# A change to a kernel

A Trainium2 kernel in raw Bass. Each change is traced through the code before it is run; then its result is given, and at the end why.

## The inputs

From the reference program:

~~~python
D_MODEL = 2048
BATCH = 1
SEQ = 256
DEPTH = 1
CHUNK = 64
HEAD_DIM = 128
SWA_Q_HEADS = 8
SWA_KV_HEADS = 2
WINDOW = 128
WINDOW_CHUNKS = WINDOW // CHUNK
SB_HEADS = 8
SB_BLOCK = 128
DN_HEADS = 8
DN_CONV = 4
SWA_Q_W = SWA_Q_HEADS * HEAD_DIM
SWA_KV_W = SWA_KV_HEADS * HEAD_DIM
SB_W = SB_HEADS * HEAD_DIM
DN_W = DN_HEADS * HEAD_DIM
IN_WIDTHS = (SWA_Q_W, SWA_KV_W, SWA_KV_W,
             SB_W, SB_W, SB_W,
             3 * DN_W, DN_HEADS, DN_HEADS, DN_W,
             D_MODEL, D_MODEL, D_MODEL)
N_IN = sum(IN_WIDTHS)
N_GROUPS = 4
EXPERTS_PER_GROUP = 8
N_EXPERTS = N_GROUPS * EXPERTS_PER_GROUP
TOP_K = 2
D_EXPERT = 512
MOE_BLOCK = 128
PLE_DIM = 256
kernel_name = "hybrid_swa_stickbreak_gdn_hiermoe"
~~~

The reference program's inputs, by name, type and shape:

~~~text
x: float32 [1, 256, 2048]
p: float32 [1, 1, 256, 256]
mix_norm: float32 [1, 2048]
w_in: float32 [1, 2048, 14864]
swa_q_norm: float32 [1, 128]
swa_k_norm: float32 [1, 128]
swa_sinks: float32 [1, 8]
sb_q_norm: float32 [1, 128]
sb_k_norm: float32 [1, 128]
dn_conv: float32 [1, 4, 3072]
dn_a_log: float32 [1, 8]
dn_dt_bias: float32 [1, 8]
dn_out_norm: float32 [1, 128]
w_branch_a: float32 [1, 1024, 2048]
w_branch_b: float32 [1, 1024, 2048]
w_branch_c: float32 [1, 1024, 2048]
w_out: float32 [1, 2048, 2048]
ffn_norm: float32 [1, 2048]
w_group: float32 [1, 2048, 4]
b_group: float32 [1, 4]
w_router: float32 [1, 2048, 32]
b_router: float32 [1, 32]
w_e_gate: float32 [1, 32, 2048, 512]
w_e_up: float32 [1, 32, 2048, 512]
w_e_down: float32 [1, 32, 512, 2048]
ple_norm: float32 [1, 2048]
w_ple_gate: float32 [1, 2048, 2048]
w_ple_proj: float32 [1, 256, 2048]
~~~

## The kernel

This version passes the check below. Parts that the changes do not touch are left out, as marked.

~~~python
import concourse.bass as bass
from concourse import mybir
from contextlib import ExitStack
F32 = mybir.dt.float32
F32R = mybir.dt.float32r
I32 = mybir.dt.int32
ALU = mybir.AluOpType
ACT = mybir.ActivationFunctionType
AX = mybir.AxisListType
ds = bass.ds
P = 128
D = 2048
KT = D // P
S = 256
TT = S // P
CH = 64
NCH = S // CH
NH = 8
SWQ, SWK, SWV = 0, 1024, 1280
# ... lines 20 to 22 left out
N_IN = GATE + 3 * D
# ... lines 24 to 35 left out
PAIRS, PRO = 4, 4
# ... lines 37 to 49 left out
def hybrid_trunk(nc, x, p, mix_norm, w_in, swa_q_norm, swa_k_norm, swa_sinks, sb_q_norm, sb_k_norm, dn_conv,
                 dn_a_log, dn_dt_bias, dn_out_norm, w_branch_a, w_branch_b, w_branch_c, w_out, ffn_norm, w_group,
                 b_group, w_router, b_router, w_e_gate, w_e_up, w_e_down, ple_norm, w_ple_gate, w_ple_proj, out):
    ctx = ExitStack()
    with ctx:
        def sb(name, shape, dt=F32):
            return ctx.enter_context(nc.sbuf_tensor(name, shape, dt))
# ... lines 57 to 70 stand in the diff
            name = base.get(name, (name, 0))[0]
            if name not in sems:
                sems[name] = ctx.enter_context(nc.semaphore(name))
            return sems[name]
        def event(name, n):
            name, before = base.get(name, (name, 0))
            return sem(name), n + before
# ... lines 78 to 80 left out
        x_tok = sb("x_tok", [P, TT, D])
        xnT_at = -(-nc.sbuf_base // 32) * 32
        xnT = sb("xnT", [P, KT, S])
# ... lines 84 to 87 left out
        outs = mo[:, 4096:10240].rearrange("p (b h s) -> p b h s", b=3, h=NH)
        Gb = hp[:, 0:2048].rearrange("p (h s) -> p h s", h=NH)
        nBb = hp[:, 2048:4096].rearrange("p (h s) -> p h s", h=NH)
        slot = [ring[:, 2048 * s:2048 * s + 2048].rearrange("p (t n) -> p t n", t=KT) for s in range(8)]
# ... lines 92 to 99 left out
        sq_sb, r_sb, qk_sb, qk_dn, vt_sw, sq_dn, r_dn = (tmp(512) for _ in range(7))
        am, smx = tmp(384), tmp(384)
        r_sw = tmp(256)
        za, sp = tmp(384), tmp(384)
# ... lines 104 to 111 left out
        abw, abT = r_dn[:, 0:S], r_dn[:, S:2 * S]
        abw = abw.rearrange("p (t n) -> p t n", t=KT)
        v_sb = v_sb.rearrange("p (t n) -> p t n", t=TT)
        vt_sw = vt_sw.rearrange("p (g n) -> p g n", g=2)
# ... lines 116 to 124 left out
        rb = sb("rb", [P, 64])
        gains = sb("gains", [P, 8])
        ng, ngf, ngp, ngr = (sb(n, [P, KT]) for n in ("ng", "ngf", "ngp", "ngr"))
        rs2 = sb("rs2", [P, 8])
        convw = sb("convw", [P, 24, 4])
        epsb = sb("epsb", [P, 1])
        ident, ones, nones, negL, upper = (sb(n, [P, P]) for n in ("ident", "ones", "nones", "negL", "upper"))
# ... lines 132 to 162 left out
        dump = mo[:, 4096:6144]
        unit_slot = [ring[:, 2048 * i:2048 * i + 2048].rearrange("p (t n) -> p t n", t=4) for i in range(PAIRS)]
        xh = nc.alloc_sbuf_tensor_at("xh", [P, KT, S], F32R, offset=x_tok_at)
        xl = nc.alloc_sbuf_tensor_at("xl", [P, KT, S], F32R, offset=xnT_at)
        wh = [nc.alloc_sbuf_tensor_at(f"wh{p}", [P, KT, P], F32R, offset=ring_at + 8192 * (PAIRS + p)) for p in range(PAIRS)]
        wl = [nc.alloc_sbuf_tensor_at(f"wl{p}", [P, KT, P], F32R, offset=ring_at + 8192 * p) for p in range(PAIRS)]
        x3h = nc.alloc_sbuf_tensor_at("x3h", [P, KT, S], F32R, offset=mo_at + 4 * 4096)
        x3l = nc.alloc_sbuf_tensor_at("x3l", [P, KT, S], F32R, offset=xnT_at)
        plh = [nc.alloc_sbuf_tensor_at(f"plh{i}", [P, 8, 512], F32R, offset=o) for i, o in enumerate((hp_at, ring_at + 16384 * 2))]
        pll = [nc.alloc_sbuf_tensor_at(f"pll{i}", [P, 8, 512], F32R, offset=ring_at + 16384 * PL_PIECE[i]) for i in range(4)]
        abh, abl = (nc.alloc_sbuf_tensor_at(n, [P, KT, 16], F32R, offset=mo_at + 4 * o) for n, o in (("abh", 8192), ("abl", 8448)))
        uh, ul = ([w[:].rearrange("p t n -> p (t n)").rearrange("p (k n) -> p k n", k=4) for w in ws] for ws in (wh, wl))
        oh = nc.alloc_sbuf_tensor_at("oh", [P, 3, NH, S], F32R, offset=ring_at + 4 * 16384)
        ol = nc.alloc_sbuf_tensor_at("ol", [P, 3, NH, S], F32R, offset=mo_at + 4 * 4096)
        mh = nc.alloc_sbuf_tensor_at("mh", [P, KT, S], F32R, offset=mo_at)
        ml = nc.alloc_sbuf_tensor_at("ml", [P, KT, S], F32R, offset=hp_at)
# ... lines 179 to 181 left out
        m_flat += [xnT[:, :, :].rearrange("p t s -> p (t s)").rearrange("p (a n) -> p a n", a=1),
# ... lines 183 to 190 left out
        bank = [ctx.enter_context(nc.psum_tensor(f"bank{i}", [P, 512], F32)) for i in range(8)]
# ... lines 192 to 198 left out
        w_in_v = w_in.rearrange("a (t p) n -> p (a t) n", p=P)
# ... lines 200 to 206 left out
        out_v = out.rearrange("a (t p) n -> p (a t) n", p=P)
        def tile_cols(s, h):
            return (DNQ, DNK, DNV, SBV, SBQ, SBK, DNZ, SWQ)[s] + h * P
        ctx.enter_context(nc.allow_non_contiguous_dma(reason="small parameters by partition"))
# ... lines 211 to 219 stand in the diff
                     (rows[0:1, 24:28], b_group), (rows[0:1, 28:60], b_router),
                     (gains[:, 0:1], swa_q_norm.rearrange("a p -> p a")),
                     (gains[:, 1:2], swa_k_norm.rearrange("a p -> p a")),
                     (gains[:, 2:3], sb_q_norm.rearrange("a p -> p a")),
# ... lines 224 to 227 left out
                     (ngr[:], ffn_norm.rearrange("a (t p) -> p (a t)", p=P)),
                     (wr[:, :, 0:4], w_group.rearrange("a (t p) n -> p (a t) n", p=P)),
                     (wr[:, :, 4:36], w_router.rearrange("a (t p) n -> p (a t) n", p=P))]
            small += [(convw[:, :, j:j + 1], dn_conv[:, j, :].rearrange("a (c p) -> p c a", p=P)) for j in range(4)]
# ... lines 232 to 239 stand in the diff
            with sp.Fori(1, NH) as h:
                for s in range(8):
                    sp.wait_ge(*event("tile_mm", 8 * h + s + 1))
                    sp.dma_start(slot[s % PAIRS], w_in_v[:, :, ds(tile_cols(s, 1) + (h - 1) * P, P)])\
                        .then_inc(sem(f"full{s % PAIRS}"), 16)
            def unit_load(u):
                if u < PAIRS:
                    sp.wait_ge(*event("tile_mm", 8 * NH + u + 1))
                else:
                    sp.wait_ge(*event("unit_mm", u - PAIRS + 1))
# ... lines 250 to 252 left out
                else:
                    for i in range(12):
                        n, b = i // 3, i % 3
                        if u in gate_units(i):
                            k = 4 * (u - gate_units(i)[0])
                            of = w_in_v[:, k:k + 4, GATE + b * D + 512 * n:GATE + b * D + 512 * n + 512]
# ... lines 259 to 261 left out
                sp.dma_start(unit_slot[u % PAIRS], of).then_inc(sem(f"ufull{u % PAIRS}"), 16)
# ... lines 263 to 268 left out
            for u in range(NU):
                unit_load(u)
                if u == 74:
# ... lines 272 to 275 left out
                    sp.dma_start(x_tok[:], x.rearrange("a (t p) n -> p (a t) n", p=P)).then_inc(sem("x_in"), 16)
# ... lines 277 to 315 left out
            for n in range(4):
                for t in range(TT):
                    sp.wait_ge(*event("result", 2 * n + t + 1))
                    sp.dma_start(out_v[:, t, n * 512:n * 512 + 512], x_tok[:, t, n * 512:n * 512 + 512])\
# ... lines 320 to 322 left out
        def _(pool):
            sel_ = pool.affine_select
            pool.iota(ioi, pattern=[[1, NSLOT + WIN]], base=0, channel_multiplier=0)
            pool.memset(ident[:], 0.0)
            pool.memset(ones[:], 1.0)
# ... lines 328 to 331 left out
            pool.drain()
            pool.tensor_copy(iota[:], ioi).then_inc(sem("iota"), 1)
            sel_(out=ident[:], in_=ident[:], compare_op=ALU.not_equal, fill=1.0, base=0, pattern=[[-1, P]],
                 channel_multiplier=1).then_inc(sem("ident"), 1)
            sel_(out=negL[:], in_=nones[:], compare_op=ALU.is_ge, fill=0.0, base=0, pattern=[[-1, P]], channel_multiplier=1)
            sel_(out=upper[:], in_=ones[:], compare_op=ALU.is_gt, fill=0.0, base=0, pattern=[[1, P]], channel_multiplier=-1)
            for b in (0, 2):
                sel_(out=capsb[:, b, :], in_=capsb[:, b, :], compare_op=ALU.is_gt, fill=-BIG, base=0,
                     pattern=[[1, P]], channel_multiplier=-1)
            sel_(out=capdn, in_=capdn, compare_op=ALU.is_ge, fill=-BIG, base=0, pattern=[[1, P]], channel_multiplier=-1)
            sel_(out=nmask, in_=nones[:], compare_op=ALU.is_gt, fill=0.0, base=0, pattern=[[1, P]], channel_multiplier=-1)
            sel_(out=cumc, in_=ones[:], compare_op=ALU.is_ge, fill=0.0, base=0, pattern=[[1, P]], channel_multiplier=-1)
            sel_(out=sufc, in_=ones[:], compare_op=ALU.is_gt, fill=0.0, base=0, pattern=[[-1, P]], channel_multiplier=1)
            pool.drain()
            pool.memset(masksw[CH:P, 1, CH:P], -BIG)
            pool.drain()
            pool.memset(masksw[0:CH, 0, CH:P], -BIG)
            pool.memset(masksw[0:CH, 2, CH:P], -BIG)
            pool.drain()
            pool.memset(masksw[:, 1, 0:CH], -BIG)
            pool.tensor_scalar(desc[:, 0:NG], iota[:, 0:NG], -1.0, float(NG), ALU.mult, ALU.add)
            pool.tensor_scalar(desc[:, NG:NG + NE], iota[:, 0:NE], -1.0, float(NE), ALU.mult, ALU.add)
            pool.tensor_scalar(thr[:], iota[0:NE, 0:8], float(WIN), float(WIN), ALU.mult, ALU.add)
            pool.drain().then_inc(sem("consts"), 1)
# ... lines 356 to 367 stand in the diff
            pool.drain()
            pool.tensor_tensor(abl[:], abw, abh[:], ALU.subtract).then_inc(sem("ab_parts"), 1)
            def lo_pieces(p, t):
                pool.wait_ge(*event("w_hi", t + 1))
                for k in range(0, KT, 4):
                    i = pool.tensor_tensor(wl[p][:, k:k + 4, :], slot[p][:, k:k + 4, :], wh[p][:, k:k + 4, :], ALU.subtract)
                i.then_inc(sem("w_lo"), 1)
            for s in range(1, 8, 2):
                lo_pieces(s % PAIRS, s + PRO)
            with pool.Fori(1, NH) as h:
                for s in range(1, 8, 2):
                    lo_pieces(s % PAIRS, 8 * h + s + PRO)
            lo_pieces(1, 8 * NH + 1 + PRO)
        @block.tensor
        def _(pe):
            mm = pe.matmul
            pe.wait_ge(*event("ident", 1))
            def transposes(src, ready, evac, base):
                for i in range(8):
                    t, k = i // 4, 4 * (i % 4)
                    if i % 4 == 0:
                        pe.wait_ge(*event(ready, base // 4 + t + 1))
                    if i >= 4:
                        pe.wait_ge(*event(evac, base + i - 3))
                    for j in range(4):
                        m = pe.transpose(bank[2 + i % 4][:, j * P:j * P + P], src(t, k + j), ident[:])
                    m.then_inc(sem(evac + "_in"), 1)
            transposes(lambda t, k: x_n[:, t, k * P:k * P + P], "x_n", "xnT", 0)
            def tile(to, p, t, lo, part=0, parts=1, hold=None):
                steps = [(w_, x_, k) for w_, x_ in ((wh[p], xh), (wh[p], xl), (wl[p], xh)) for k in range(KT)]
                n = len(steps) // parts
                if part == 0:
                    pe.wait_ge(*event("w_hi", t + 1))
# ... lines 401 to 407 stand in the diff
                        hold()
                    m = mm(to, w_[:, k, :], x_[:, k, :], start=(i == 0), stop=(i == len(steps) - 1))
# ... lines 410 to 416 stand in the diff
            pe.wait_ge(*event("ab_parts", 1))
            for i, (w_, x_) in enumerate(((abh, xh), (abh, xl), (abl, xh))):
# ... lines 419 to 433 stand in the diff
            m.then_inc(sem("vT"), 1)
            def dense(h, q, hold=None):
# ... lines 436 to 442 stand in the diff
            def mix(m, n, dense):
                for q in range(4):
                    dense(q)
                pe.wait_ge(*event("sb_sq", n))
                mm(bank[5][:], ones[:], sq_sb, start=True, stop=True).then_inc(sem("sb_ss"), 1)
                for t in range(TT):
                    m_ = pe.transpose(bank[2][:, t * P:t * P + P], raw_v[:, t * P:t * P + P], ident[:])
                m_.then_inc(sem("sb_vT"), 1)
                dense(4)
                pe.wait_ge(*event("dn_sq", n))
                pe.wait_ge(*event("sb_rt", n))
                mm(bank[5][:], ones[:], sq_dn, start=True, stop=True).then_inc(sem("dn_ss"), 1)
                dense(5)
                pe.wait_ge(*event("dn_rt", n))
                pe.wait_ge(*event("sw_sq", n))
                mm(bank[5][:, 0:S], ones[:], sq_sw, start=True, stop=True).then_inc(sem("sw_ss"), 1)
                dense(6)
                dense(7)
# ... lines 461 to 465 left out
                dense(8)
                pe.wait_ge(*event("dn_qk", n))
                for t in range(TT):
                    pe.transpose(bank[6][:, t * P:t * P + P], qk_dn[:, S + t * P:S + t * P + P], ident[:])
                for t in range(TT):
                    m_ = pe.transpose(bank[6][:, S + t * P:S + t * P + P], cv[:, 2 * S + t * P:2 * S + t * P + P], ident[:])
# ... lines 472 to 479 left out
                dense(9)
# ... lines 481 to 500 left out
                for r in range(6):
                    dense(13 + r, lambda: (pe.wait_ge(*event("dn_round", 6 * n - 5 + r)),
# ... lines 503 to 530 left out
                dense(19, lambda: (pe.wait_ge(*event("dn_T", n)), pe.wait_ge(*event("dn_n21", n))))
                for t in range(TT):
                    mm(yt_psum[:, 0, t, :], n21[BLOCKS[1], t, :], inv[BLOCKS[1], t, CH:P], start=True, stop=True)
                for t in range(TT):
                    m_ = pe.transpose(yt_psum[:, 1, t, :], inv[BLOCKS[0], t, 0:CH], ident[0:CH, 0:CH])
                m_.then_inc(sem("dn_y"), 1)
                dense(20, lambda: pe.wait_ge(*event("dn_yt", n)))
# ... lines 538 to 540 left out
                dense(21)
# ... lines 542 to 545 left out
                dense(22)
                dense(23)
# ... lines 548 to 550 left out
                dense(24)
                dense(25)
# ... lines 553 to 557 left out
                dense(26)
                dense(27)
                pe.wait_ge(*event("dn_vn", 2 * n))
                mm(bank[4][:, P:S], vn[:, P:S], attnT[:, P:S], start=False, stop=True).then_inc(sem("dn_o"), 1)
                dense(28)
                dense(29)
                dense(30)
                dense(31)
# ... lines 566 to 581 stand in the diff
                    mm(bank[4 + i % 2][:], ones[:], (cv if i % 2 == 0 else ex)[:, 0:512], start=True, stop=True)\
                        .then_inc(sem("diag_mm"), 1)
            with pe.Fori(1, NH) as h:
                mix(h - 1, h, lambda q, hold=None: dense(h, q, hold))
            def unit(u, to, hi, lo, k0, first, last, a=0, b=24, hold=None):
                p = u % PAIRS
                steps = [(x_, w_, t, k) for x_, w_ in ((hi, uh), (lo, uh), (hi, ul)) for t in range(TT) for k in range(4)]
                if a == 0:
                    pe.wait_ge(*event("u_hi", u + 1))
# ... lines 591 to 597 stand in the diff
                        hold()
                    m = mm(to[t][:], x_(k0 + k, t), w_[p][:, k, :], start=(first and j < 8 and k == 0),
                           stop=(last and j >= 16 and k == 3))
                if b == 24:
                    m.then_inc(sem("unit_mm"), 1)
            tok = lambda t: slice(t * P, t * P + P)
            def gate_unit(i, j, a=0, b=24, hold=None):
                unit(gate_units(i)[j], bank[2 * (i % 2):2 * (i % 2) + 2], lambda k, t: xh[:, k, tok(t)],
                     lambda k, t: xl[:, k, tok(t)], 4 * j, j == 0, j == 3, a, b, hold)
            def first_gates(q, hold=None):
                if q == 0:
                    pe.wait_ge(*event("raw", 8 * NH))
                if q == FIRST:
                    pe.wait_ge(*event("sb_out", NH))
# ... lines 612 to 617 left out
            mix(NH - 1, NH, first_gates)
# ... lines 619 to 655 left out
            def part_logits(n):
# ... lines 657 to 660 left out
                if n == 2:
                    m.then_inc(sem("lT_mm"), 1)
# ... lines 663 to 681 left out
            for t in range(TT):
                pe.wait_ge(*event("x1T", 7 + t))
                logits = bank[7][:, t * 36:t * 36 + 36]
# ... lines 685 to 687 left out
            m.then_inc(sem("logits"), 1)
# ... lines 689 to 692 left out
            m.then_inc(sem("pT_mm"), 1)
# ... lines 694 to 699 left out
            mm(bank[6][0:NE, 128:256], O[:, 1, :], ones[:], start=False, stop=True).then_inc(sem("counts"), 1)
# ... lines 701 to 706 left out
            mm(bank[2][:, 64:96], nwb, ident[0:NE, 0:NE], start=True, stop=True).then_inc(sem("slots"), 1)
# ... lines 708 to 714 left out
            def window(v, gate_full, full, odd):
# ... lines 716 to 753 left out
                pe.transpose(bank[2][:, S:S + P], hh, ident[:]).then_inc(sem("hT_mm"), 1)
                pe.wait_ge(*event("hidT", v))
                for i in range(2):
                    pe.wait_ge(*event(f"mfull{4 + i}", full))
# ... lines 758 to 766 left out
            def expert(h, odd):
                e = 2 * h + odd
                gate_full, full = (h + 1) * 16, (e + 1) * 16
# ... lines 770 to 852 left out
        def bc(ap, shape):
            return ap.to_broadcast(shape)
        @block.scalar
        def _(act):
            def f(out, in_, func, **kw):
                return act.activation(out, in_, func, **kw)
            def load_exp_ln():
                act.add_instruction(mybir.InstLoadActFuncSet(act_func_set_id=EXP_LN_SET, name=nc.get_next_instruction_name(),
                                                             engine=mybir.EngineType.Activation))
            def inverse_root(to, of, scale):
                f(to, of, ACT.Ln, scale=scale, bias=epsb[:, 0:1])
# ... lines 864 to 901 stand in the diff
            f(gt[:, 5, :].rearrange("p (t h) -> p t h", t=TT), ab_psum[:, :, 8:16], ACT.Exp, scale=-1.0)
            act.drain()
            f(gt[:, 1, :], gt[:, 1, :], ACT.Exp, scale=-1.0)
            act.drain()
            f(gt[:, 1, :], gt[:, 1, :], ACT.Ln, bias=1.0).then_inc(sem("ab_sp"), 1)
            act.wait_ge(*event("gc_sb", 1))
            f(gt[:, 1, :], gt[:, 6, :], ACT.Exp)
            f(head[:, F_KD:F_KD + 2, :], gt[:, 7, :].rearrange("p (t h) -> p t h", t=TT), ACT.Exp)\
                .then_inc(sem("gc_exp"), 1)
            def decay_rows(i):
                act.wait_ge(*event("diag_mm", i + 1))
                t, hq = i // 4, (i // 2) % 2
                f(Gb[:, 4 * hq:4 * hq + 4, t * P:t * P + P], bank[4][:].rearrange("p (h n) -> p h n", h=4), ACT.Copy)
                act.drain().then_inc(sem("Gb"), 1)
            def evacuate(s, h):
                to = (raw_dn[:, 0, 3:], raw_dn[:, 1, 3:], raw_dn[:, 2, 3:], raw_v, raw_sb[:, 0, :], raw_sb[:, 1, :],
                      raw_z, raw_sw)[s]
                act.wait_ge(*event("tile_mm", 8 * h + s + PRO + 1))
                f(to, bank[s % 2][:, 0:S], ACT.Copy).then_inc(sem("raw"), 1)
            def mix(n, evac, hi, sigmoid_conv):
                act.drain()
                f(sq_sb, raw_sb[:, :, :].rearrange("p a s -> p (a s)"), ACT.Square).then_inc(sem("sb_sq"), 1)
                act.wait_ge(*event("dn_silu", n))
                f(sq_dn, cv[:, 0:2 * S], ACT.Square).then_inc(sem("dn_sq"), 1)
                f(sq_sw, raw_sw, ACT.Square).then_inc(sem("sw_sq"), 1)
                load_exp_ln()
                act.wait_ge(*event("sb_ss", n))
                inverse_root(r_sb, bank[5][:], 1.0 / P).then_inc(sem("sb_rt"), 1)
                evac(0)
                act.wait_ge(*event("head", n))
                act.wait_ge(*event("dn_ss", n))
                inverse_root(r_dn, bank[5][:], 1.0).then_inc(sem("dn_rt"), 1)
                hi(2)
                act.wait_ge(*event("sw_ss", n))
                inverse_root(r_sw, bank[5][:, 0:S], 1.0 / P).then_inc(sem("sw_rt"), 1)
                act.wait_ge(*event("sb_vT", n))
                f(v_sb, bank[2][:, 0:S].rearrange("p (t n) -> p t n", t=TT), ACT.Copy).then_inc(sem("sb_v"), 1)
                hi(3)
                evac(1)
                act.wait_ge(*event("sb_z", n))
                f(za, bank[3][:, 0:384], ACT.Abs)
                act.drain()
                f(za, za, ACT.Exp, scale=-1.0)
                act.drain()
# ... lines 946 to 966 left out
                f(pm[BLOCKS[1], :, :], nT_psum[BLOCKS[1], :, CH:P], ACT.Copy).then_inc(sem("dn_roundp"), 1)
                f(n21[BLOCKS[1], :, :], nT_psum[BLOCKS[1], :, 0:CH], ACT.Copy).then_inc(sem("dn_n21"), 1)
                act.wait_ge(*event("sw_prT", n))
                f(pT, bank[4][:, 0:384], ACT.Copy).then_inc(sem("sw_pT"), 1)
                hi(5)
                for r in range(5):
                    act.wait_ge(*event("dn_sqr", 6 * n - 5 + r))
                    f(pm, pm_psum, ACT.Copy).then_inc(sem("dn_roundp"), 1)
# ... lines 975 to 989 left out
                f(yt[0:CH, :, :, :], yt_psum, ACT.Copy).then_inc(sem("dn_yt"), 1)
                evac(4)
                act.wait_ge(*event("dn_w", n))
                f(nwT, bank[7][:, 0:P], ACT.Copy, scale=-1.0).then_inc(sem("dn_nw"), 1)
# ... lines 994 to 999 left out
                f(sq_dn[:, 0:S], bank[4][:, 0:S], ACT.Square).then_inc(sem("dn_osq"), 1)
# ... lines 1001 to 1003 left out
                inverse_root(r_dn[:, 0:S], bank[5][:, 0:S], 1.0 / P).then_inc(sem("dn_ort"), 1)
# ... lines 1005 to 1016 left out
            def unit_hi(u):
                act.wait_ge(*event(f"ufull{u % PAIRS}", 16 * (u // PAIRS + 1)))
                f(uh[u % PAIRS], unit_slot[u % PAIRS], ACT.Copy).then_inc(sem("u_hi"), 1)
# ... lines 1020 to 1030 left out
            def x1_squares(n):
                for t in range(TT):
                    act.wait_ge(*event("x1", 2 * n + t + 1))
                    f(ysb, x_tok[:, t, n * 512:n * 512 + 512], ACT.Square,
                      accum_out=sm[:, 4 * t + n:4 * t + n + 1])
                    act.drain()
            def o_hi(b):
                f(oh[:, b, :, :], outs[:, b, :, :], ACT.Copy).then_inc(sem("o_hi"), 1)
            mix(NH, lambda s: o_hi(s - 4) if s in (4, 5) else None, unit_hi, lambda: sig(0))
            unit_hi(10)
            act.wait_ge(*event("head", NH + 1))
# ... lines 1042 to 1053 left out
            act.wait_ge(*event("lT_mm", 1))
            f(lT, bank[6][0:NG + NE, 0:S], ACT.Copy).then_inc(sem("lT"), 1)
# ... lines 1056 to 1058 left out
            act.drain()
            inverse_root(rs2[:, 4:6], rs2[:, 0:2], 1.0 / D).then_inc(sem("x1_rms"), 1)
            act.drain()
            for t in range(TT):
                f(h_tok[:, t, :, :], x_tok[:, t, :].rearrange("p (c k) -> p k c", k=KT), ACT.Copy,
                  scale=rs2[:, 4 + t:5 + t]).then_inc(sem("h_tok"), 1)
# ... lines 1065 to 1068 left out
            act.drain().then_inc(sem("gexps"), 1)
            def window(v):
# ... lines 1071 to 1073 left out
                f(swT, bank[2][:, 0:S].rearrange("p (t n) -> p t n", t=TT), ACT.Copy).then_inc(sem("swT"), 1)
                act.wait_ge(*event("hT_mm", v))
                f(hT, bank[2][:, S:S + P], ACT.Copy).then_inc(sem("hidT"), 1)
                act.wait_ge(*event("y_mm", v))
                f(ysb, bank[3][:], ACT.Copy).then_inc(sem("y"), 1)
# ... lines 1079 to 1089 left out
            def ple_hi(q):
# ... lines 1091 to 1096 left out
                for k in range(4 * half, 4 * half + 4):
                    i = f(plh[u % 2][:, k, :], pl_slot[u % 4][:, k, :], ACT.Copy,
# ... lines 1099 to 1113 left out
            for t in range(TT):
                f(dump3, x_tok[:, t, :], ACT.Square, accum_out=rs2[:, t:t + 1])
                act.drain()
            inverse_root(rs2[:, 4:6], rs2[:, 0:2], 1.0 / D)
            act.drain()
            for q in range(4, 8):
                ple_hi(q)
            for n in range(4):
                for t in range(TT):
# ... lines 1123 to 1125 left out
                    f(pe_e[t], bank[ACC_BANK[n] + t][:], ACT.Sigmoid, scale=rs2[:, 4 + t:5 + t]).then_inc(sem("ple_sig"), 1)
# ... lines 1127 to 1129 left out
        def _(dve):
            tt, ts, stt = dve.tensor_tensor, dve.tensor_scalar, dve.scalar_tensor_tensor
            def nxt():
                dve.drain()
# ... lines 1134 to 1153 stand in the diff
            for part in range(3):
                c = F_CONV + 4 * part
                dve.tensor_copy(head[:, c:c + 4, :], convw[:, 8 * part:8 * part + 8, :].rearrange("p h j -> p j h"))
            ts(gains[:, 5:6], gains[:, 2:3], HS, None, ALU.mult)
            ts(gains[:, 6:7], gains[:, 0:1], HS, None, ALU.mult)
            dve.wait_ge(*event("rows_bc", 1))
            dve.tensor_copy(rb[:, 0:60], bank[6][:, 0:60]).then_inc(sem("rb"), 1)
            nxt()
            dve.tensor_copy(head[:, F_SINK, :], rb[:, 16:24])
            dve.wait_ge(*event("ksw_rt", 1))
            stt(kT_sw[:].rearrange("p g s -> p (g s)"), bank[0][:], gains[:, 1:2], r_sb, ALU.mult, ALU.mult)\
                .then_inc(sem("kT_sw"), 1)
            lo(0, 4)
            dve.wait_ge(*event("ab_tok", 1))
            tth = lambda a: a.rearrange("p (t h) -> p t h", t=TT)
            g_ = lambda i: tth(gt[:, i, :])
            tt(g_(0), ab_psum[:, :, 0:8], bc(rb[:, 0:8].unsqueeze(1), [P, TT, 8]), ALU.add).then_inc(sem("ab_v"), 1)
            dve.wait_ge(*event("ab_sp", 1))
# ... lines 1172 to 1174 left out
            stt(g_(4), g_(2), -1.0, bc(gt[:, 3, 0:8].unsqueeze(1), [P, TT, 8]), ALU.mult, ALU.mult).then_inc(sem("g"), 1)
            dve.reciprocal(head[:, F_BETA:F_BETA + 2, :], g_(5))
            dve.wait_ge(*event("gc", 1))
# ... lines 1178 to 1180 left out
            dve.wait_ge(*event("gc_exp", 1))
            tt(head[:, F_BEG:F_BEG + 2, :], g_(1), head[:, F_BETA:F_BETA + 2, :], ALU.mult)
            def diag(i):
                t, hq, kind = i // 4, (i // 2) % 2, i % 2
                src = g_(6) if kind == 0 else head[:, F_BETA:F_BETA + 2, :]
                tt((cv, ex)[i % 2][:, 0:512].rearrange("p (h n) -> p h n", h=4),
                   bc(ident[:].unsqueeze(1), [P, 4, P]), bc(src[:, t, 4 * hq:4 * hq + 4].unsqueeze(2), [P, 4, P]),
                   ALU.mult).then_inc(sem("diag"), 1)
            def neg_beta(i):
                t, hq = i // 4, (i // 2) % 2
                tt(nBb[:, 4 * hq:4 * hq + 4, t * P:t * P + P], bank[5][:].rearrange("p (h n) -> p h n", h=4),
                   bc(nmask.unsqueeze(1), [P, 4, P]), ALU.mult).then_inc(sem("diag_bc"), 1)
# ... lines 1193 to 1209 left out
            dve.wait_ge(*event("vt_sw", 1))
            dve.drain().then_inc(sem("head"), 1)
# ... lines 1212 to 1227 left out
            def mix(n, next_tap, next_silu, lo):
                one = ds(n - 1, 1)
                dve.drain()
# ... lines 1231 to 1252 left out
                tt(spd, spd, bc(upper[:].unsqueeze(1), [P, 2, P]), ALU.mult).then_inc(sem("sb_sp"), 1)
# ... lines 1254 to 1311 left out
                lo(8)
# ... lines 1313 to 1317 left out
                lo(9)
            dve.memset(inv[BLOCKS[1], :, 0:CH], 0.0)
            for j in range(4):
                tap(j, 1)
                if j == 1:
                    lo(2, 10)
            silu(1)
            lo(0, 12)
            with dve.Fori(1, NH) as h:
                mix(h, lambda j: tap(j, h + 1), lambda: silu(h + 1), lambda s: lo(s % PAIRS, 8 * h + s + PRO) if s % 2 == 0 else None)
            def unit_lo(u):
                dve.wait_ge(*event("u_hi", u + 1))
                tt(ul[u % PAIRS], unit_slot[u % PAIRS], uh[u % PAIRS], ALU.subtract).then_inc(sem("u_lo"), 1)
            def o_lo(b):
                dve.wait_ge(*event("o_hi", b + 1))
                tt(ol[:, b, :, :], outs[:, b, :, :], oh[:, b, :, :], ALU.subtract).then_inc(sem("o_lo"), 1)
            mix(NH, lambda j: None, lambda: o_lo(0), lambda s: (unit_lo(s), o_lo(1) if s == 8 else None))
# ... lines 1335 to 1348 left out
            def merged_lo(n):
                for t in range(TT):
                    dve.wait_ge(*event("mT_hi", 2 * n + t + 1))
                    tt(ml[:, 4 * n:4 * n + 4, t * P:t * P + P], bank[6 + t][:].rearrange("p (k n) -> p k n", k=4),
# ... lines 1353 to 1359 stand in the diff
            def x1_evac(n):
                for t in range(TT):
                    dve.wait_ge(*event("x1T_in", 2 * n + t + 1))
                    if n == 2:
# ... lines 1364 to 1366 left out
                    tt(x1T[n % 2][:, :, t * P:t * P + P], bank[4 + t][:].rearrange("p (k n) -> p k n", k=4),
                       bc(ngr[:, 4 * n:4 * n + 4].unsqueeze(2), [P, 4, P]), ALU.mult).then_inc(sem("x1T"), 1)
# ... lines 1369 to 1385 left out
            dve.wait_ge(*event("logits", 1))
            R = lambda i: rsm[:, i, :]
            b8 = lambda i, w: bc(rsm[:, i, :].unsqueeze(2), [P, TT, w])
            dve.wait_ge(*event("x1_rms", 1))
            for t in range(TT):
                stt(lg[:, t, :], bank[7][:, 36 * t:36 * t + 36], rs2[:, 4 + t:5 + t], rb[:, 24:60], ALU.mult, ALU.add)
# ... lines 1392 to 1398 left out
            tt(g4, g4, bc(desc[:, 0:NG].unsqueeze(1), [P, TT, NG]), ALU.mult)
# ... lines 1400 to 1432 left out
            tt(R(7), R(4), R(2), ALU.subtract).then_inc(sem("maxes"), 1)
            O = rt[:, 6]
            tt(O, oh1, oh2, ALU.add).then_inc(sem("chosen"), 1)
            dve.wait_ge(*event("pT_mm", 1))
            dve.tensor_copy(kT_sw[:].rearrange("p j s -> p (j s)"), bank[0][:]).then_inc(sem("pT"), 1)
            dve.wait_ge(*event("counts", 1))
# ... lines 1439 to 1444 left out
            ts(nwb, bc(thr[:, 0:1], [NE, P]), 1.0, None, ALU.add).then_inc(sem("windows"), 1)
            dve.wait_ge(*event("gexps", 1))
# ... lines 1447 to 1458 left out
            dve.wait_ge(*event("slots", 1))
# ... lines 1460 to 1463 left out
            ts(jobs[0:1, 0, :], bank[2][0:1, 64:96], 1.0, None, ALU.subtract).then_inc(sem("jobs"), 1)
# ... lines 1465 to 1468 left out
            dve.drain().then_inc(sem("y"), 1)
# ... lines 1470 to 1524 left out
            def chunk_lo(i):
                t, j = i // 4, i % 4
                hi = x3h[:, 4 * j:4 * j + 4, t * P:t * P + P]
                dve.wait_ge(*event("x3_hi", CHUNK_ORDER.index(i) + 1))
                tt(x3l[:, 4 * j:4 * j + 4, t * P:t * P + P], bank[CHUNK_BANK[i]][:].rearrange("p (k n) -> p k n", k=4), hi,
                   ALU.subtract).then_inc(sem("x3_lo"), 1)
# ... lines 1531 to 1545 left out
            def result(n):
                for t in range(TT):
# ... lines 1548 to 1551 left out
                    tt(x_tok[:, t, c], x_tok[:, t, c], pe_e[t], ALU.add).then_inc(sem("result"), 1)
# ... lines 1553 to 1577 left out
~~~

## The check

Each version is built for the chip and then run in the instruction-level simulator with its race detector on. The run must end, and the outputs must be finite and agree with the reference within bounds. A version can fail by a data race, a semaphore race, a deadlock, NaN or inf, wrong values, a read of memory that it has not written, or a refusal by the build. The simulator fills memory that was never written with NaN and refuses most reads of bytes that still belong to an earlier tile. The race detector takes semaphore waits and drains, with what follows from them, as order. Queue order serves between TensorE's matmuls and transposes, except in the row-tile case below; on another engine it does not order a compute instruction's write after an earlier compute instruction's read, whatever the distance. It also counts as data races, when nothing orders them, two engines on one PSUM bank and 32-partition quadrant, reads included; two matmuls from different row tiles of one tiling mode into one bank and quadrant; and two Pool instructions in which different Q7 cores both read or both write the same 16 partitions, the cores being counted from each operand's start partition. A wait on an engine's compute instruction covers its earlier compute instructions. Most reads of SBUF or PSUM bytes last written under another tensor's name are refused, padding included.

## Change 1, to the kernel above

~~~diff
--- before.py
+++ after.py
@@ -57,14 +57,14 @@
         sems = {}
         base = {name: (group, i) for group, names in (
             ("pool_step", ("iota", "ident", "consts")),
-            ("pe_step", ("rows_bc", "abT", "ab_tok", "ksw_ss", "vT", "gc", "lT_mm", "logits", "pT_mm", "counts", "slots")),
-            ("act_step", ("x_rms", "abT_sb", "ksw_sq", "ksw_rt", "v_raw", "vt_sw", "ab_sp", "gc_exp", "x1_rms", "gexps")),
+            ("pe_step", ("ksw_ss", "rows_bc", "abT", "vT", "ab_tok", "gc", "lT_mm", "logits", "pT_mm", "counts", "slots")),
+            ("act_step", ("x_rms0", "x_rms", "ksw_sq", "ksw_rt", "v_raw", "abT_sb", "vt_sw", "ab_sp", "gc_exp", "x1_rms", "gexps")),
             ("dve_step", ("eps", "rb", "kT_sw", "ab_v", "g", "gc_sb", "maxes", "chosen", "pT", "windows",
                           "jobs"))) for i, name in enumerate(names)}
         base.update(x3T_in=("xnT_in", 8))
         for b in range(PAIRS):
             base[f"ufull{b}"] = (f"full{b}", 16 * (1 + 2 * NH))
-        base["u_hi"], base["u_lo"] = ("w_hi", PRO + 8 * NH), ("v_lo", 4 * NH + 1)
+        base["u_hi"], base["u_lo"] = ("w_hi", PRO + 8 * NH), ("v_lo", 4 * NH + 2)
         for b in PL_PIECE:
             base[f"plfull{b}"] = (f"mfull{b}", 16 * (NE // 2 if b < 2 else NE))
         def sem(name):
@@ -211,9 +211,10 @@
         block = ctx.enter_context(nc.Block())
         @block.sync
         def _(sp):
-            sp.dma_start(x_tok[:], x.rearrange("a (t p) n -> p (a t) n", p=P)).then_inc(sem("x_in"), 16)
+            for t in range(TT):
+                sp.dma_start(x_tok[:, t, :], x.rearrange("a (t p) n -> p (a t) n", p=P)[:, t, :]).then_inc(sem(f"x_in{t}"), 16)
             sp.dma_start(ng[:], mix_norm.rearrange("a (t p) -> p (a t)", p=P)).then_inc(sem("ng_in"), 16)
-            for s, c in enumerate((SWK, SWK + P)):
+            for s, c in enumerate((SWK, SWK + P, SWV, SWV + P)):
                 sp.dma_start(slot[s], w_in_v[:, :, c:c + P]).then_inc(sem(f"full{s}"), 16)
             small = [(abw[:], w_in_v[:, :, DNAB:DNAB + 16]),
                      (rows[0:1, 0:8], dn_dt_bias), (rows[0:1, 8:16], dn_a_log), (rows[0:1, 16:24], swa_sinks),
@@ -232,8 +233,6 @@
             for i, (to, of) in enumerate(small):
                 sp.dma_start(to, of).then_inc(sem("small_in"), 16)
             assert len(small) == SMALL
-            for s, c in enumerate((SWV, SWV + P)):
-                sp.dma_start(slot[2 + s], w_in_v[:, :, c:c + P]).then_inc(sem(f"full{2 + s}"), 16)
             for s in range(8):
                 sp.wait_ge(*event("tile_mm", s + 1))
                 sp.dma_start(slot[s % PAIRS], w_in_v[:, :, ds(tile_cols(s, 0), P)]).then_inc(sem(f"full{s % PAIRS}"), 16)
@@ -356,12 +355,10 @@
             def lo(p, t):
                 pool.wait_ge(*event("w_hi", t + 1))
                 pool.tensor_tensor(wl[p][:], slot[p], wh[p][:], ALU.subtract).then_inc(sem("w_lo"), 1)
-            lo(0, 0)
-            for i in range(8):
-                t, k = i // 4, 4 * (i % 4)
-                pool.wait_ge(*event("x_hi", i + 1))
-                pool.tensor_tensor(xl[:, k:k + 4, t * P:t * P + P], xnT[:, k:k + 4, t * P:t * P + P],
-                                   xh[:, k:k + 4, t * P:t * P + P], ALU.subtract).then_inc(sem("x_lo"), 1)
+            for k in range(0, KT, 4):
+                pool.wait_ge(*event("x_hi", k // 4 + 1))
+                pool.tensor_tensor(xl[:, k:k + 4, 0:P], xnT[:, k:k + 4, 0:P], xh[:, k:k + 4, 0:P], ALU.subtract)\
+                    .then_inc(sem("x_lo0"), 1)
             lo(1, 1)
             pool.wait_ge(*event("small_in", 16 * SMALL))
             pool.tensor_copy(abh[:], abw)
@@ -401,7 +398,8 @@
                 for i in range(part * n, part * n + n):
                     w_, x_, k = steps[i]
                     if parts == 1 and i == KT:
-                        pe.wait_ge(*event("x_lo", 8))
+                        pe.wait_ge(*event("x_lo0", 4))
+                        pe.wait_ge(*event("x_lo1", 4))
                     if i == 2 * KT:
                         pe.wait_ge(*event(*lo))
                     if hold and i == part * n + n - 1:
@@ -410,7 +408,11 @@
                 return m
             pe.wait_ge(*event("x_hi", 8))
             for g in range(2):
-                tile(bank[0][:, g * S:g * S + S], g, g, ("w_lo", g + 1)).then_inc(sem("tile_mm"), 1)
+                tile(bank[0][:, g * S:g * S + S], g, g, ("w_lo" if g else "v_lo", 1)).then_inc(sem("tile_mm"), 1)
+            tile(bank[1][:, 0:S], 2, 2, ("v_lo", 2)).then_inc(sem("tile_mm"), 1)
+            pe.wait_ge(*event("ksw_sq", 1))
+            mm(bank[2][:], ones[:], sq_sb, start=True, stop=True).then_inc(sem("ksw_ss"), 1)
+            tile(bank[1][:, S:2 * S], 3, 3, ("v_lo", 3)).then_inc(sem("tile_mm"), 1)
             pe.wait_ge(*event("small_in", 16 * SMALL))
             pe.wait_ge(*event("consts", 1))
             mm(bank[6][:, 0:60], ones[0:1, :], rows[0:1, 0:60], start=True, stop=True).then_inc(sem("rows_bc"), 1)
@@ -419,15 +421,6 @@
                 for k in range(KT):
                     m = mm(bank[7][0:16, 0:S], w_[:, k, :], x_[:, k, :], start=(i + k == 0), stop=(i == 2 and k == KT - 1))
             m.then_inc(sem("abT"), 1)
-            pe.wait_ge(*event("abT_sb", 1))
-            pe.wait_ge(*event("rb", 1))
-            for t in range(TT):
-                m = pe.transpose(bank[6][:, 64 + 16 * t:80 + 16 * t], abT[0:16, t * P:t * P + P], ident[0:16, 0:16])
-            m.then_inc(sem("ab_tok"), 1)
-            for g in range(2):
-                tile(bank[1][:, g * S:g * S + S], 2 + g, 2 + g, ("v_lo", g + 1)).then_inc(sem("tile_mm"), 1)
-            pe.wait_ge(*event("ksw_sq", 1))
-            mm(bank[2][:], ones[:], sq_sb, start=True, stop=True).then_inc(sem("ksw_ss"), 1)
             pe.wait_ge(*event("v_raw", 1))
             for i in range(2 * TT):
                 m = pe.transpose(bank[3][:, i * P:i * P + P], sq_dn[:, i * P:i * P + P], ident[:])
@@ -436,7 +429,7 @@
                 s = q // 4
                 if q % 4 == 0 and not (isinstance(h, int) and 8 * h + s < 2):
                     pe.wait_ge(*event("raw", 8 * h + s - 1))
-                m = tile(bank[s % 2][:, 0:S], s % PAIRS, 8 * h + s + PRO, ("v_lo", 4 * h + s // 2 + 3) if s % 2 == 0 else ("w_lo", 4 * h + s // 2 + 3),
+                m = tile(bank[s % 2][:, 0:S], s % PAIRS, 8 * h + s + PRO, ("v_lo", 4 * h + s // 2 + 4) if s % 2 == 0 else ("w_lo", 4 * h + s // 2 + 2),
                          q % 4, 4, hold)
                 if q % 4 == 3:
                     m.then_inc(sem("tile_mm"), 1)
@@ -566,16 +559,21 @@
                 pe.wait_ge(*event("dn_osq", n))
                 mm(bank[5][:, 0:S], ones[:], sq_dn[:, 0:S], start=True, stop=True).then_inc(sem("dn_oss"), 1)
             pe.wait_ge(*event("kT_sw", 1))
-            pe.wait_ge(*event("v_raw", 1))
-            for q in range(4):
+            dense(0, 0)
+            pe.wait_ge(*event("abT_sb", 1))
+            pe.wait_ge(*event("rb", 1))
+            for t in range(TT):
+                m = pe.transpose(bank[6][:, 64 + 16 * t:80 + 16 * t], abT[0:16, t * P:t * P + P], ident[0:16, 0:16])
+            m.then_inc(sem("ab_tok"), 1)
+            for q in range(1, 5):
                 dense(0, q)
             pe.wait_ge(*event("g", 1))
             mm(bank[7][:, 0:16], cumc, gt[:, 4, :], start=True, stop=True)
             mm(bank[7][:, 16:32], sufc, gt[:, 4, :], start=True, stop=True).then_inc(sem("gc"), 1)
-            for q in range(4, 32):
+            for q in range(5, 32):
                 dense(0, q)
-                if q % 2 == 1 and q // 2 - 2 < 8:
-                    i = q // 2 - 2
+                if q % 2 == 0 and q // 2 - 3 < 8:
+                    i = q // 2 - 3
                     pe.wait_ge(*event("diag", i + 1))
                     if i >= 2:
                         pe.wait_ge(*event("diag_bc", i - 1))
@@ -591,7 +589,7 @@
                 for j in range(a, b):
                     x_, w_, t, k = steps[j]
                     if j == 16 and u == 1:
-                        pe.wait_ge(*event("w_lo", 4 * NH + 3))
+                        pe.wait_ge(*event("w_lo", 4 * NH + 2))
                     elif j == 16:
                         pe.wait_ge(*event("u_lo", u + 1 if u else 2))
                     if hold and j == b - 1:
@@ -864,38 +862,38 @@
                 act.drain()
                 return f(to, to, ACT.Exp, scale=-0.5)
             load_exp_ln()
-            def mean_squares(ready):
-                for t in range(TT):
-                    f(dump, x_tok[:, t, :], ACT.Square, accum_out=rs2[:, t:t + 1])
-                    act.drain()
-                inverse_root(rs2[:, 4:6], rs2[:, 0:2], 1.0 / D).then_inc(sem(ready), 1)
-            act.wait_ge(*event("x_in", 16))
             act.wait_ge(*event("eps", 1))
-            mean_squares("x_rms")
+            for t in range(TT):
+                act.wait_ge(*event(f"x_in{t}", 16))
+                f(dump, x_tok[:, t, :], ACT.Square, accum_out=rs2[:, t:t + 1])
+                act.drain()
+                inverse_root(rs2[:, 4 + t:5 + t], rs2[:, t:t + 1], 1.0 / D).then_inc(sem("x_rms" if t else "x_rms0"), 1)
             def hi(h, s):
                 p, before = s % PAIRS, 0 if isinstance(h, int) and h < 0 else 1 + 2 * h + s // PAIRS
                 act.wait_ge(*event(f"full{p}", 16 * (before + 1)))
                 f(wh[p][:], slot[p], ACT.Copy).then_inc(sem("w_hi"), 1)
+            def x_hi(t):
+                for k in range(0, KT, 4):
+                    act.wait_ge(*event("xnT", 4 * t + k // 4 + 1))
+                    f(xh[:, k:k + 4, t * P:t * P + P], xnT[:, k:k + 4, t * P:t * P + P], ACT.Copy).then_inc(sem("x_hi"), 1)
+            x_hi(0)
             hi(-1, 0)
+            x_hi(1)
             hi(-1, 1)
-            for i in range(8):
-                t, k = i // 4, 4 * (i % 4)
-                act.wait_ge(*event("xnT", i + 1))
-                f(xh[:, k:k + 4, t * P:t * P + P], xnT[:, k:k + 4, t * P:t * P + P], ACT.Copy).then_inc(sem("x_hi"), 1)
             hi(-1, 2)
             hi(-1, 3)
+            act.wait_ge(*event("tile_mm", 2))
+            f(sq_sb, bank[0][:], ACT.Square).then_inc(sem("ksw_sq"), 1)
+            act.wait_ge(*event("ksw_ss", 1))
+            inverse_root(r_sb, bank[2][:], 1.0 / P).then_inc(sem("ksw_rt"), 1)
+            act.wait_ge(*event("tile_mm", 4))
+            f(sq_dn, bank[1][:], ACT.Copy).then_inc(sem("v_raw"), 1)
+            hi(0, 0)
             act.wait_ge(*event("abT", 1))
             f(abT[0:16, :], bank[7][0:16, 0:S], ACT.Copy).then_inc(sem("abT_sb"), 1)
-            act.wait_ge(*event("tile_mm", 2))
-            f(sq_sb, bank[0][:], ACT.Square).then_inc(sem("ksw_sq"), 1)
-            hi(0, 0)
-            act.wait_ge(*event("ksw_ss", 1))
-            inverse_root(r_sb, bank[2][:], 1.0 / P).then_inc(sem("ksw_rt"), 1)
-            hi(0, 1)
-            act.wait_ge(*event("tile_mm", 4))
-            f(sq_dn, bank[1][:], ACT.Copy).then_inc(sem("v_raw"), 1)
             act.wait_ge(*event("vT", 1))
             f(vt_sw, bank[3][:].rearrange("p (g n) -> p g n", g=2), ACT.Copy).then_inc(sem("vt_sw"), 1)
+            hi(0, 1)
             act.wait_ge(*event("ab_v", 1))
             f(gt[:, 1, :], gt[:, 0, :], ACT.Abs)
             f(gt[:, 3, 0:8], rb[:, 8:16], ACT.Exp)
@@ -1134,20 +1132,25 @@
             dve.memset(epsb[:], EPS).then_inc(sem("eps"), 1)
             dve.memset(raw_dn[:, :, 0:3], 0.0)
             dve.wait_ge(*event("iota", 1))
-            def evac_T(to, evac, g):
-                for i in range(8):
-                    t, k = i // 4, 4 * (i % 4)
-                    dve.wait_ge(*event(evac + "_in", i + 1))
-                    tt(to[:, k:k + 4, t * P:t * P + P], bank[2 + i % 4][:].rearrange("p (k n) -> p k n", k=4),
-                       bc(g[:, k:k + 4].unsqueeze(2), [P, 4, P]), ALU.mult).then_inc(sem(evac), 1)
-            dve.wait_ge(*event("x_rms", 1))
-            for t in range(TT):
+            def x_norm(t):
+                dve.wait_ge(*event("x_rms" if t else "x_rms0", 1))
                 ts(x_n[:, t, :], x_tok[:, t, :], rs2[:, 4 + t:5 + t], None, ALU.mult).then_inc(sem("x_n"), 1)
+            x_norm(0)
             dve.wait_ge(*event("ng_in", 16))
-            evac_T(xnT, "xnT", ng)
+            for i in range(8):
+                t, k = i // 4, 4 * (i % 4)
+                if i == 2:
+                    x_norm(1)
+                dve.wait_ge(*event("xnT_in", i + 1))
+                tt(xnT[:, k:k + 4, t * P:t * P + P], bank[2 + i % 4][:].rearrange("p (k n) -> p k n", k=4),
+                   bc(ng[:, k:k + 4].unsqueeze(2), [P, 4, P]), ALU.mult).then_inc(sem("xnT"), 1)
+            for k in range(0, KT, 4):
+                dve.wait_ge(*event("x_hi", 5 + k // 4))
+                tt(xl[:, k:k + 4, P:S], xnT[:, k:k + 4, P:S], xh[:, k:k + 4, P:S], ALU.subtract).then_inc(sem("x_lo1"), 1)
             def lo(p, t):
                 dve.wait_ge(*event("w_hi", t + 1))
                 tt(wl[p][:], slot[p], wh[p][:], ALU.subtract).then_inc(sem("v_lo"), 1)
+            lo(0, 0)
             lo(2, 2)
             lo(3, 3)
             dve.wait_ge(*event("small_in", 16 * SMALL))
@@ -1353,7 +1356,7 @@
                        mh[:, 4 * n:4 * n + 4, t * P:t * P + P], ALU.subtract).then_inc(sem("mT_lo"), 1)
             def x1_add(n):
                 dve.wait_ge(*event("unit_mm", out_units(n)[3] + 1))
-                dve.wait_ge(*event("x_in", 32))
+                dve.wait_ge(*event("x_in", 16))
                 for t in range(TT):
                     o = x_tok[:, t, n * 512:n * 512 + 512]
                     tt(o, o, bank[2 * (n % 2) + t][:], ALU.add).then_inc(sem("x1"), 1)
~~~

### Trace

1. Hunks in order.
- Groups: `pe_step` and `act_step` are reordered, `x_rms0` is added, and the `u_lo` base goes from 4*NH+1 to 4*NH+2.
- SP: x arrives as two DMAs on `x_in0` and `x_in1`; slots 2 and 3 are loaded before the small parameters.
- Pool: `lo(0, 0)` is removed, and Pool does only the token-half 0 pieces of `xl`, on `x_lo0`.
- PE: tiles wait on `x_lo0` and `x_lo1`. Tiles 2 and 3 (bank 1) and `ksw_ss` (bank 2) come before `rows_bc`. The `ab_tok` transposes move behind `dense(0, 0)`. The `w_lo`/`v_lo` thresholds change, and the diag matmuls go to even q.
- ACT: statistics per half, `x_hi(t)` interleaved with `hi`, and the `ksw_sq`, `ksw_rt`, `v_raw` and `abT_sb` order changes.
- DVE: `x_norm` per half, `xl` half 1 on `x_lo1`, a new `lo(0, 0)`, and `x1_add` waits `x_in` 16.

2. Group order. PE increments run tile 2, `ksw_ss`, tile 3, `rows_bc`, `abT`, `vT`, then `ab_tok` after `dense(0, 0)`, then `gc`. The tuple is ksw_ss, rows_bc, abT, vT, ab_tok, gc, so it agrees. ACT increments run x_rms0, x_rms, ksw_sq, ksw_rt, v_raw, abT_sb, vt_sw, ab_sp, gc_exp, which also equals its tuple. Each group has one issuing engine in the printed lines.

3. Counts of `v_lo`. DVE does `lo(0,0)`, `lo(2,2)`, `lo(3,3)`: 1, 2, 3. PE waits v_lo 1 for tile 0, 2 for tile 2 and 3 for tile 3. `lo(0,4)` makes 4; dense s=0, h=0 waits 4*0+0+4 = 4. The even tiles give 4*NH = 32 and the loop's s=8 at h=7 gives unit 0, so the total is 3+32+1 = 36. Unit 0 waits `u_lo` 2, that is 34+2 = 36. Unit 2 is the next increment, 37, and its wait is 34+3 = 37. These close.

4. Counts of `w_lo`. Pool does `lo(1,1)` = 1, and tile 1 waits ("w_lo", 1). The s=1 piece makes 2, and dense s=1 waits 0+0+2. At h=7, s=7 the wait is 28+3+2 = 33, which is 1+32. Unit 1 is 34 and its wait is 4*NH+2 = 34. Good.

5. Does `xh` overwrite `x_tok` too early? `xh` lies at `x_tok_at`. `xh[:, k:k+4, 0:P]` starts at float 256*k, so k=0 and 4 stay in floats 0..2047, which is `x_tok[:, 0, :]`; k=8 and 12 fall in 2048..4095, which is `x_tok[:, 1, :]`. ACT's k=0 piece waits xnT 1, which DVE issues after `x_norm(0)`. The k=8 piece waits xnT 3. DVE runs `if i == 2: x_norm(1)` before the third xnT product, so that wait covers the read of half 1. Half 1 pieces with k=0..7 land in the first half, read long before. ACT's own Square reads end at `act.drain()`. The split is exactly late enough.

6. Can that order lock? PE's transposes i=0..3 need only x_n 1 and fill banks 2 to 5. At i=4 PE needs x_n 2 and xnT 1. DVE does i=0 and 1, then `x_norm(1)`, which waits `x_rms` from ACT; ACT reaches it before any `x_hi`. No cycle.

7. `xl` in place over `xnT`. Pool waits x_hi 1..4 and ACT's `x_hi(0)` gives them in k order; DVE waits 5..8 for half 1. Each piece writes only bytes that ACT has already read, and byte ranges of the two engines are disjoint. DVE's products reached ACT through `xnT`, so Pool's read is ordered by way of x_hi. PE waits 4 on each of `x_lo0` and `x_lo1` before its first `xl` read at i = 16. All operands are SBUF starting at partition 0, legal for both engines.

8. Per-half statistics. Square writes rs2[:, t], drain, Ln, drain, Exp with the increment. The second Square writes rs2[:, 1] and `dump` again; a drain stands after the first Square, so the `dump` rewrite is ordered. DVE reads rs2[:, 4] while ACT writes columns 1 and 5. The new overlap is `x_norm(0)` writing `x_n` beside ACT's second write of `dump` = mo[:, 4096:6144]. The line placing `x_n` is left out; nothing printed shows an overlap.

9. `ones` before `consts`: `ksw_ss` now runs before PE waits `consts`. `pool.memset(ones[:], 1.0)` precedes a drain and the `ident` increment, and PE waits `ident` first. Later Pool work only reads `ones`. Closed.

10. PSUM. Bank 2: DVE's last read is before xnT 8, implied by PE's x_hi 8 wait, so `ksw_ss` is safe. Bank 0: ACT's Square and DVE's `kT_sw` read are covered by PE's wait on kT_sw before `dense(0, 0)`. Bank 1: the second v_raw wait is gone, yet the one before the vT transposes remains and precedes dense q=4. The Trainium skill's PSUM page says a starting matmul clears written bits for the whole bank: tile 3 starts in bank 1 after tile 2 has finished, so no open sum is lost. Bank 6: `ab_tok` waits `rb`. Bank 7: `gc` follows the abT_sb wait.

11. Weight buffers. `hi(0, 0)` waits full0 at 32; that DMA waits tile_mm 1, and tile 0 waited v_lo 1, so DVE's and PE's reads of wh[0] are over. `hi(0, 1)` is the same through tile_mm 2 and w_lo 1. w_hi numbers remain 1..4, 5, 6.

12. Deadlock in the prologue. ACT's chain is hi(-1,3), tile_mm 2, ksw_sq, ksw_ss, tile_mm 4, v_raw, hi(0,0), abT_sb, vT, hi(0,1), ab_v. PE gives tile_mm 2 without ACT beyond hi(-1,1), then ksw_ss, tile 3, abT, vT. `dense(0, 0)` needs w_hi 5 and kT_sw; `dense(0, 2)` needs v_lo 4, which follows kT_sw on DVE; `dense(0, 4)` needs w_hi 6, issued before ACT's ab_v wait. `ab_tok` comes before all of DVE's `g` chain. No cycle.

13. Diag matmuls. Now q=6 gives i=0, q=14 gives i=4, q=20 gives i=7; eight in all, none negative since q starts at 5. Each moves one quarter later. `dense(0, 10)` and `dense(0, 18)` contain v_lo waits 5 and 6 and now precede diag 2 and 6. Where DVE issues those two `lo` calls is left out, so this cannot be settled from printed lines; the printed diag, `neg_beta` and `decay_rows` waits form no cycle themselves.

14. Earlier ACT writes. `sq_sb`, `r_sb` and `sq_dn` are now written before `rows_bc`. `abw` and `abT` lie in `r_dn`, which none of these touch by printed name. The definition of `rows` is left out.

15. `x_in` is now incremented only by the late reload, so 16 is its full count, and `x1_add` waits 16. The Trainium skill's DMA page calls for one semaphore per in-flight transfer; `x_in0` and `x_in1` keep to that.

16. Weighing: no fault follows from the printed lines. The riskiest new access is `xh` over `x_tok[:, 1, :]`, closed by `x_norm(1)` at i == 2 against the xnT 3 wait. The residual risk is the unseen DVE order around the diag products and unseen aliases of `x_n` and `rows`. The forecast is a pass.

Verdict before the run: it passes the check (chance of passing: 80 in 100).

### Result

The version passed the check. It also gave the right result on a Trainium2 chip.

## Why change 1 passed

A near version failed with a semaphore race:

~~~text
SemaphoreRace: Activation (I-6151) waits for semaphore $100 x_in >= 16, which can be met by SP (I-76) (incremented it to 16) and also by SP (I-77) (incremented it to 32): on hardware the wait may pass after either.
~~~

From that version to this one:

~~~diff
--- before.py
+++ after.py
@@ -213,5 +213,5 @@
         def _(sp):
             for t in range(TT):
-                sp.dma_start(x_tok[:, t, :], x.rearrange("a (t p) n -> p (a t) n", p=P)[:, t, :]).then_inc(sem("x_in"), 16)
+                sp.dma_start(x_tok[:, t, :], x.rearrange("a (t p) n -> p (a t) n", p=P)[:, t, :]).then_inc(sem(f"x_in{t}"), 16)
             sp.dma_start(ng[:], mix_norm.rearrange("a (t p) -> p (a t)", p=P)).then_inc(sem("ng_in"), 16)
             for s, c in enumerate((SWK, SWK + P, SWV, SWV + P)):
@@ -865,5 +865,5 @@
             act.wait_ge(*event("eps", 1))
             for t in range(TT):
-                act.wait_ge(*event("x_in", 16 * (t + 1)))
+                act.wait_ge(*event(f"x_in{t}", 16))
                 f(dump, x_tok[:, t, :], ACT.Square, accum_out=rs2[:, t:t + 1])
                 act.drain()
@@ -1357,5 +1357,5 @@
             def x1_add(n):
                 dve.wait_ge(*event("unit_mm", out_units(n)[3] + 1))
-                dve.wait_ge(*event("x_in", 48))
+                dve.wait_ge(*event("x_in", 16))
                 for t in range(TT):
                     o = x_tok[:, t, n * 512:n * 512 + 512]
~~~

The easiest place to break is the split of the x load. SP issues two DMAs back to back with nothing between them, and ACT starts on `x_tok[:, t, :]` as each arrives.

This version gives each DMA its own count: `.then_inc(sem(f"x_in{t}"), 16)`, with `act.wait_ge(*event(f"x_in{t}", 16))` before each Square. In the printed lines each count has one increment, so reaching 16 means exactly that half has landed.

The near version put both DMAs on `x_in` and waited `16 * (t + 1)`. Its message names that pair: SP I-76 takes the count to 16, I-77 to 32, and Activation I-6151, waiting for 16, may be met by either. The deciding rule stands in both message and skill: the Trainium skill's page on DMA says two DMAs in flight on one semaphore can fill each other's count, because their engines finish independently, and asks for one semaphore per in-flight slot. ACT could then square bytes not yet landed; no chip run of the near version is shown.

The late reload keeps `x_in` to itself, so the `x1_add` wait is 16, where the near version needed 48. The kernel before the change loaded x with one DMA, and its next `x_in` increment was the late reload, awaited at 32.

The reuse of `x_tok` by `xh` also holds: `x_norm(1)` runs before the third `xnT` product.

The trace in hindsight. The forecast was right. Step 15 closes the place where the near version failed, though the last step ranks the `xh` overlay as riskiest; step 5's account of that overlay is correct.

Step 14 is false in "are now written before `rows_bc`" for two of its three buffers. Only `sq_sb` is ordered so, through PE's `ksw_sq` wait before `ksw_ss`. The writes of `r_sb` and `sq_dn` follow `ksw_ss` and tile_mm 4 on ACT, and PE goes on to `rows_bc` without waiting for either.

Steps 8, 13 and 14 left open the place of `x_n`, the unseen DVE order round the diag products, and `rows`. The pass shows that the check finds no fault there. The recounted totals, 36 for `v_lo` and 34 for `w_lo`, hold.

To carry over. When one DMA is split into several that are in flight together, check that each partial wait has its own semaphore, and recount every later wait on the old one.
